# Rescheduling the Vector engine's low-limb subtractions within the modulation and normalisation loop

A Trainium2 kernel in raw Bass, reviewed for correctness before it was run.

## The reference

~~~python
import jax, jax.numpy as jnp
from jax import lax
import numpy as np
D_MODEL = 2048
BATCH = 1
SEQ = 512
DEPTH = 1
DEC_BATCH = 8
DEC_SEQ = 8
PAST_LEN = 2048
PAGE_SIZE = 128
A_WINDOWS = (128, 512, 2048)
A_DILATIONS = (1, 4, 16)
A_GROUPS = 3
A_HEADS = 8
A_HEAD_DIM = 128
A_WIDTH = A_HEADS * A_HEAD_DIM
A_QBLOCK = 128
ATT_SCALE = A_HEAD_DIM ** -0.5
SSM_D_INNER = D_MODEL
SSM_HEAD_DIM = 64
SSM_HEADS = SSM_D_INNER // SSM_HEAD_DIM
SSM_GROUPS = 8
SSM_D_STATE = 128
SSM_CONV_W = 4
SSM_CHUNK = 128
SSM_CONV_DIM = SSM_D_INNER + 2 * SSM_GROUPS * SSM_D_STATE
QKV_WIDTH = A_GROUPS * A_WIDTH
IN_SPLITS = (QKV_WIDTH, QKV_WIDTH, QKV_WIDTH, A_WIDTH, SSM_D_INNER, SSM_CONV_DIM, SSM_HEADS, D_MODEL, D_MODEL)
IN_WIDTH = sum(IN_SPLITS)
NORM_EPS = 1e-6
kernel_name = "hybrid_dilated_attn_ssd_step"
def _rmsnorm(x, g):
    xf = x.astype(jnp.float32)
    y = xf * lax.rsqrt(jnp.mean(xf * xf, axis=-1, keepdims=True) + NORM_EPS)
    return (y * g.astype(jnp.float32)).astype(x.dtype)
def _masked_softmax_lse(scores, mask):
    s = jnp.where(mask, scores, -jnp.inf)
    m = jnp.max(s, axis=-1, keepdims=True)
    e = jnp.exp(s - m)
    z = jnp.sum(e, axis=-1, keepdims=True)
    return e / z, (m + jnp.log(z))[..., 0]
def _dilated_attn_prompt(q, k, v, window, dilation):
    bsz, s, h, e = q.shape
    nk = window // dilation
    L = s // dilation
    qb = A_QBLOCK
    nb = -(-L // qb)
    lp = nb * qb
    def to_sub(t):
        return t.reshape(bsz, L, dilation, h, e).transpose(0, 2, 1, 3, 4)
    qs = jnp.pad(to_sub(q), ((0, 0), (0, 0), (0, lp - L), (0, 0), (0, 0))).reshape(bsz, dilation, nb, qb, h, e)
    kpad = ((0, 0), (0, 0), (nk, lp - L), (0, 0), (0, 0))
    ks = jnp.pad(to_sub(k), kpad)
    vs = jnp.pad(to_sub(v), kpad)
    kj = jnp.arange(qb + nk)
    idx = jnp.arange(nb)[:, None] * qb + kj[None, :]
    kb = ks[:, :, idx]
    vb = vs[:, :, idx]
    scores = jnp.einsum('bdnqhe,bdnkhe->bdnhqk', qs, kb, preferred_element_type=jnp.float32) * ATT_SCALE
    dist = jnp.arange(qb)[:, None] + nk - kj[None, :]
    key_sub = idx[:, None, :] - nk
    mask = (dist >= 0) & (dist <= nk) & (key_sub >= 0)
    p, lse = _masked_softmax_lse(scores, mask[None, None, :, None])
    o = jnp.einsum('bdnhqk,bdnkhe->bdnqhe', p.astype(vb.dtype), vb, preferred_element_type=jnp.float32)
    o = o.reshape(bsz, dilation, lp, h, e)[:, :, :L].transpose(0, 2, 1, 3, 4).reshape(bsz, s, h, e)
    lse = lse.transpose(0, 1, 2, 4, 3).reshape(bsz, dilation, lp, h)[:, :, :L]
    lse = lse.transpose(0, 2, 1, 3).reshape(bsz, s, h)
    return o, lse
def _dilated_attn_decode(q, k_new, v_new, kv_buf, window, dilation):
    wb = kv_buf.shape[1]
    t = q.shape[1]
    nk = window // dilation
    k_ctx = jnp.concatenate([kv_buf[:, :, 0], k_new], axis=1)
    v_ctx = jnp.concatenate([kv_buf[:, :, 1], v_new], axis=1)
    idx = wb + jnp.arange(t)[:, None] - jnp.arange(nk + 1)[None, :] * dilation
    valid = idx >= 0
    idxc = jnp.maximum(idx, 0)
    kg = k_ctx[:, idxc]
    vg = v_ctx[:, idxc]
    scores = jnp.einsum('bthe,btkhe->bthk', q, kg, preferred_element_type=jnp.float32) * ATT_SCALE
    p, lse = _masked_softmax_lse(scores, valid[None, :, None, :])
    o = jnp.einsum('bthk,btkhe->bthe', p.astype(vg.dtype), vg, preferred_element_type=jnp.float32)
    new_buf = jnp.concatenate([kv_buf, jnp.stack([k_new, v_new], axis=2)], axis=1)[:, t:]
    return o, lse, new_buf
def _ssd(xs, dt, a, bm, cm, h0):
    f32 = jnp.float32
    bsz, l, nh, p = xs.shape
    g, n = bm.shape[2], bm.shape[3]
    r = nh // g
    chunk = SSM_CHUNK if l % SSM_CHUNK == 0 else l
    nc = l // chunk
    xdt = (xs.astype(f32) * dt[..., None]).reshape(bsz, nc, chunk, g, r, p)
    bc = bm.astype(f32).reshape(bsz, nc, chunk, g, n)
    cc = cm.astype(f32).reshape(bsz, nc, chunk, g, n)
    da = (dt * a).reshape(bsz, nc, chunk, g, r).transpose(0, 3, 4, 1, 2)
    cs = jnp.cumsum(da, axis=-1)
    tri = jnp.tril(jnp.ones((chunk, chunk), dtype=bool))
    decay = jnp.exp(jnp.where(tri, cs[..., :, None] - cs[..., None, :], -jnp.inf))
    cb = jnp.einsum('bclgn,bcsgn->bgcls', cc, bc)
    y_diag = jnp.einsum('bgcls,bgrcls,bcsgrp->bclgrp', cb, decay, xdt)
    decay_states = jnp.exp(cs[..., -1:] - cs)
    states = jnp.einsum('bcsgn,bgrcs,bcsgrp->bcgrpn', bc, decay_states, xdt)
    states = jnp.concatenate([h0.astype(f32).reshape(bsz, 1, g, r, p, n), states], axis=1)
    cz = jnp.cumsum(jnp.pad(cs[..., -1], ((0, 0), (0, 0), (0, 0), (1, 0))), axis=-1)
    tri_c = jnp.tril(jnp.ones((nc + 1, nc + 1), dtype=bool))
    decay_chunk = jnp.exp(jnp.where(tri_c, cz[..., :, None] - cz[..., None, :], -jnp.inf))
    new_states = jnp.einsum('bgrzc,bcgrpn->bzgrpn', decay_chunk, states)
    y_off = jnp.einsum('bclgn,bcgrpn,bgrcl->bclgrp', cc, new_states[:, :-1], jnp.exp(cs))
    y = (y_diag + y_off).reshape(bsz, l, nh, p)
    final = new_states[:, -1].reshape(bsz, nh, p, n).astype(h0.dtype)
    return y, final
def _layer(x, c, kv_bufs, conv_state, ssm_state, decode,
           w_ada, b_ada, g_pre, g_post, w_in, conv_w, conv_b, dt_bias, a_log, d_skip, g_ssm, w_o_a, w_o_b, w_o):
    bsz, l, _ = x.shape
    mod = jax.nn.silu(c) @ w_ada + b_ada
    shift, scale, gate = jnp.split(mod, 3, axis=-1)
    h = _rmsnorm(x, g_pre) * (1 + scale[:, None]) + shift[:, None]
    proj = h @ w_in
    cuts = [int(i) for i in np.cumsum(IN_SPLITS)[:-1]]
    q, k, v, z_a, z_b, xbc, dt_raw, r_a, r_b = jnp.split(proj, cuts, axis=-1)
    q = q.reshape(bsz, l, A_GROUPS, A_HEADS, A_HEAD_DIM)
    k = k.reshape(bsz, l, A_GROUPS, A_HEADS, A_HEAD_DIM)
    v = v.reshape(bsz, l, A_GROUPS, A_HEADS, A_HEAD_DIM)
    outs, lses, new_bufs = [], [], []
    for gi in range(A_GROUPS):
        w, d = A_WINDOWS[gi], A_DILATIONS[gi]
        qg, kg, vg = q[:, :, gi], k[:, :, gi], v[:, :, gi]
        if decode:
            o, lse, nbuf = _dilated_attn_decode(qg, kg, vg, kv_bufs[gi], w, d)
        else:
            o, lse = _dilated_attn_prompt(qg, kg, vg, w, d)
            nbuf = jnp.stack([kg, vg], axis=2)[:, -min(w, l):]
        outs.append(o)
        lses.append(lse)
        new_bufs.append(nbuf)
    wts = jax.nn.softmax(jnp.stack(lses, axis=0), axis=0)
    o_a = jnp.sum(wts[..., None] * jnp.stack(outs, axis=0), axis=0)
    o_a = o_a.reshape(bsz, l, A_WIDTH).astype(x.dtype) * jax.nn.silu(z_a)
    p_a = o_a @ w_o_a
    ext = jnp.concatenate([conv_state, xbc], axis=1)
    conv = conv_b
    for kk in range(SSM_CONV_W):
        conv = conv + conv_w[kk] * ext[:, kk:kk + l]
    new_conv = ext[:, l:]
    xbc_act = jax.nn.silu(conv)
    xs, bm, cm = jnp.split(xbc_act, [SSM_D_INNER, SSM_D_INNER + SSM_GROUPS * SSM_D_STATE], axis=-1)
    xs = xs.reshape(bsz, l, SSM_HEADS, SSM_HEAD_DIM)
    bm = bm.reshape(bsz, l, SSM_GROUPS, SSM_D_STATE)
    cm = cm.reshape(bsz, l, SSM_GROUPS, SSM_D_STATE)
    dt = jax.nn.softplus(dt_raw.astype(jnp.float32) + dt_bias.astype(jnp.float32))
    a = -jnp.exp(a_log.astype(jnp.float32))
    y, new_ssm = _ssd(xs, dt, a, bm, cm, ssm_state)
    y = y + xs.astype(jnp.float32) * d_skip.astype(jnp.float32)[:, None]
    yg = y.reshape(bsz, l, SSM_D_INNER) * jax.nn.silu(z_b.astype(jnp.float32))
    yg = yg.reshape(bsz, l, SSM_GROUPS, SSM_D_INNER // SSM_GROUPS)
    yg = yg * lax.rsqrt(jnp.mean(yg * yg, axis=-1, keepdims=True) + NORM_EPS)
    yn = (yg.reshape(bsz, l, SSM_D_INNER) * g_ssm.astype(jnp.float32)).astype(x.dtype)
    p_b = yn @ w_o_b
    merged = jax.nn.sigmoid(r_a) * p_a + jax.nn.sigmoid(r_b) * p_b
    out = merged @ w_o
    y_out = x + gate[:, None] * _rmsnorm(out, g_post)
    return y_out, new_bufs, new_conv, new_ssm
def setup_inputs(seed: int = 0) -> dict:
    key = jax.random.key(seed)
    ks = jax.random.split(key, 24)
    f32 = jnp.float32
    def nrm(k, shape, s):
        return jax.random.normal(k, shape, f32) * s
    wb = [min(w, PAST_LEN) for w in A_WINDOWS]
    kv_shape = lambda n: (DEPTH, DEC_BATCH, n, 2, A_HEADS, A_HEAD_DIM)
    dt0 = jnp.exp(jax.random.uniform(ks[15], (DEPTH, SSM_HEADS), f32, np.log(1e-3), np.log(1e-1)))
    return {
        "x_prompt": nrm(ks[0], (BATCH, SEQ, D_MODEL), 1.0),
        "x_sample": nrm(ks[1], (DEC_BATCH, DEC_SEQ, D_MODEL), 1.0),
        "cache_a_w128": nrm(ks[2], kv_shape(wb[0]), 1.0),
        "cache_a_w512": nrm(ks[3], kv_shape(wb[1]), 1.0),
        "cache_a_w2048": nrm(ks[4], kv_shape(wb[2]), 1.0),
        "state_conv": nrm(ks[5], (DEPTH, DEC_BATCH, SSM_CONV_W - 1, SSM_CONV_DIM), 1.0),
        "state_ssm": nrm(ks[6], (DEPTH, DEC_BATCH, SSM_HEADS, SSM_HEAD_DIM, SSM_D_STATE), 0.1),
        "c_prompt": nrm(ks[7], (BATCH, D_MODEL), 1.0),
        "c_sample": nrm(ks[8], (DEC_BATCH, D_MODEL), 1.0),
        "w_ada": nrm(ks[9], (DEPTH, D_MODEL, 3 * D_MODEL), 0.2 * D_MODEL ** -0.5),
        "b_ada": nrm(ks[10], (DEPTH, 3 * D_MODEL), 0.01),
        "g_pre": 1.0 + nrm(ks[11], (DEPTH, D_MODEL), 0.05),
        "g_post": 1.0 + nrm(ks[12], (DEPTH, D_MODEL), 0.05),
        "w_in": nrm(ks[13], (DEPTH, D_MODEL, IN_WIDTH), D_MODEL ** -0.5),
        "conv_w": nrm(ks[14], (DEPTH, SSM_CONV_W, SSM_CONV_DIM), SSM_CONV_W ** -0.5),
        "conv_b": nrm(ks[16], (DEPTH, SSM_CONV_DIM), 0.01),
        "dt_bias": dt0 + jnp.log(-jnp.expm1(-dt0)),
        "a_log": jnp.log(jax.random.uniform(ks[17], (DEPTH, SSM_HEADS), f32, 1.0, 16.0)),
        "d_skip": 1.0 + nrm(ks[18], (DEPTH, SSM_HEADS), 0.05),
        "g_ssm": 1.0 + nrm(ks[19], (DEPTH, SSM_D_INNER), 0.05),
        "w_o_a": nrm(ks[20], (DEPTH, A_WIDTH, D_MODEL), A_WIDTH ** -0.5),
        "w_o_b": nrm(ks[21], (DEPTH, SSM_D_INNER, D_MODEL), SSM_D_INNER ** -0.5),
        "w_o": nrm(ks[22], (DEPTH, D_MODEL, D_MODEL), D_MODEL ** -0.5),
    }
def reference(x_prompt, x_sample, cache_a_w128, cache_a_w512, cache_a_w2048, state_conv, state_ssm,
              c_prompt, c_sample, w_ada, b_ada, g_pre, g_post, w_in, conv_w, conv_b, dt_bias, a_log,
              d_skip, g_ssm, w_o_a, w_o_b, w_o):
    y_prompt, y_sample = x_prompt, x_sample
    pk128, pk512, pk2048, pconv, pssm = [], [], [], [], []
    sk128, sk512, sk2048, sconv, sssm = [], [], [], [], []
    for i in range(DEPTH):
        lw = (w_ada[i], b_ada[i], g_pre[i], g_post[i], w_in[i], conv_w[i], conv_b[i], dt_bias[i], a_log[i],
              d_skip[i], g_ssm[i], w_o_a[i], w_o_b[i], w_o[i])
        b_p = x_prompt.shape[0]
        conv0 = jnp.zeros((b_p, SSM_CONV_W - 1, SSM_CONV_DIM), x_prompt.dtype)
        ssm0 = jnp.zeros((b_p, SSM_HEADS, SSM_HEAD_DIM, SSM_D_STATE), x_prompt.dtype)
        y_prompt, bufs_p, conv_p, ssm_p = _layer(y_prompt, c_prompt, None, conv0, ssm0, False, *lw)
        y_sample, bufs_s, conv_s, ssm_s = _layer(
            y_sample, c_sample, (cache_a_w128[i], cache_a_w512[i], cache_a_w2048[i]),
            state_conv[i], state_ssm[i], True, *lw)
        pk128.append(bufs_p[0]); pk512.append(bufs_p[1]); pk2048.append(bufs_p[2])
        pconv.append(conv_p); pssm.append(ssm_p)
        sk128.append(bufs_s[0]); sk512.append(bufs_s[1]); sk2048.append(bufs_s[2])
        sconv.append(conv_s); sssm.append(ssm_s)
    p_kv128, p_kv512, p_kv2048 = jnp.stack(pk128), jnp.stack(pk512), jnp.stack(pk2048)
    p_conv, p_ssm = jnp.stack(pconv), jnp.stack(pssm)
    s_kv128, s_kv512, s_kv2048 = jnp.stack(sk128), jnp.stack(sk512), jnp.stack(sk2048)
    s_conv, s_ssm = jnp.stack(sconv), jnp.stack(sssm)
    return (y_prompt, y_sample, p_kv128, p_kv512, p_kv2048, p_conv, p_ssm, s_kv128, s_kv512, s_kv2048, s_conv, s_ssm)
_drawn_inputs = setup_inputs
def setup_inputs(seed=0):
    import zlib
    import numpy as np
    out = dict(_drawn_inputs(seed))
    spreads = {}
    factors = {'g_post': 8.0, 'conv_b': 3.402, 'd_skip': 8.0, 'g_ssm': 8.0, 'w_o_a': 4.46}
    for name, (base, spread) in spreads.items():
        noise = np.random.default_rng([zlib.crc32(name.encode()), seed]).standard_normal(out[name].shape)
        drawn = base * np.exp(spread * noise) if base else spread * noise
        out[name] = __import__('jax').numpy.asarray(drawn.astype(out[name].dtype))
    for name, factor in factors.items():
        out[name] = (out[name] * factor).astype(out[name].dtype)
    return out
~~~

## The kernel before

This version passed the check below.

Parts that the change does not touch are left out, as marked.

~~~python
from contextlib import ExitStack
import concourse.bass as bass
from concourse import mybir
F32 = mybir.dt.float32
F32R = mybir.dt.float32r
ACT = mybir.ActivationFunctionType
ALU = mybir.AluOpType
AX = mybir.AxisListType.X
ds = bass.ds
P = 128
D = 2048
KT = D // P
SEQ = 512
NB = 8
NT = 8
SAMP = NB * NT
TOK = SEQ + SAMP
NSEQ = 1 + NB
GROUPS = ((128, 1), (512, 4), (2048, 16))
H = 8
E = 128
AW = H * E
QKV = 3 * AW
COL_K, COL_V, COL_ZA = QKV, 2 * QKV, 3 * QKV
COL_ZB = COL_ZA + AW
COL_XBC = COL_ZB + D
CONV = D + 2 * 8 * 128
COL_DT = COL_XBC + CONV
SH = 32
COL_R = COL_DT + SH
INW = COL_R + 2 * D
CW = 4
SG = 8
HALF = TOK // 2
BC = 256
EPS = 1e-6
SCALE = float(E) ** -0.5
SETS = [(2, c, (c,)) for c in range(8)] + [(1, c, (c, c + 4)) for c in range(4)] + [(0, 0, tuple(range(8)))]
NSETS = len(SETS)
# ... lines 40 to 69 left out
class Mem:
# ... lines 71 to 73 left out
    def sb(self, name, shape, dt=F32):
        return self.ctx.enter_context(self.nc.sbuf_tensor(name, shape, dt))
    def ps(self, name, shape=(P, 512)):
        return self.ctx.enter_context(self.nc.psum_tensor(name, list(shape), F32))
    def sem(self, name):
# ... lines 79 to 81 left out
        self.sems.append(self.nc.alloc_semaphore(name=name))
# ... lines 83 to 90 left out
UNITS = ([("q", g, h) for g in (2, 1, 0) for h in range(H)]
# ... lines 92 to 101 left out
NU = len(UNITS)
KINDS = [kind for kind, _, _ in UNITS]
UNIT = {unit: u for u, unit in enumerate(UNITS)}
NADA = 2 * KT
NGATE = KT
KA = AW // P
EARLY = (4, 12)
INSIDE = len(EARLY)
LAG = 6
STREAM = []
# ... lines 112 to 115 left out
ADA_SLOT = [s for s in range(NADA + INSIDE) if s not in EARLY]
SLOT_OF = {entry: NADA + i if i >= INSIDE else EARLY[i] for i, entry in enumerate(STREAM)}
ENTRY = {s: entry for entry, s in SLOT_OF.items()}
ENTRY.update({s: ("a", n) for n, s in enumerate(ADA_SLOT)})
SLOT, BEFORE, LOADS = [], [], []
_next = [0, 0]
PSLOTS = 4
# ... lines 123 to 138 left out
SLOT_THIRD = min(_s for _s in range(SLOT_OF["u", BLOCK0], len(SLOT)) if SLOT[_s] == 2)
THIRD_LAST = max(_s for _s in range(SLOT_OF["u", BLOCK0]) if SLOT[_s] == 2)
# ... lines 141 to 157 left out
STORED = [kind in "qkzrA" for kind in KINDS]
BY_CLASS = [kind in "qk" and g > 0 for kind, g, _ in UNITS]
STORES = [[sum(1 for v in range(u + 1) if v % 2 == c and STORED[v]) for u in range(NU)] for c in range(2)]
EVACS = [sum(1 for v in range(u + 1) if KINDS[v] not in "ABO") for u in range(NU)]
HEAD_ROWS = [u for u, kind in enumerate(KINDS) if kind in "kv"]
LAST_ROWS = [u for u, kind in enumerate(KINDS) if kind in "qkv"]
HEAD_DMAS = [{"k": 1, "v": 2}.get(kind, 0) for kind in KINDS]
LAST_DMAS = [{"q": 1, "k": 2, "v": 2}.get(kind, 0) for kind in KINDS]
HEAD_OUT = [16 * sum(HEAD_DMAS[:u + 1]) for u in range(NU)]
LAST_OUT = [16 * sum(LAST_DMAS[:u + 1]) for u in range(NU)]
DCHUNKS = [(s, c) for s in range(NSETS) for c in range(4)]
GRAINS = [(i, t) for i, (s, c) in enumerate(DCHUNKS) for t in SETS[s][2]]
FIRST = [min(n for n, (i, _) in enumerate(GRAINS) if i == j) for j in range(len(DCHUNKS))]
NGR = len(GRAINS)
NCH = len(DCHUNKS)
ATT0 = 61
PACE = 4
# ... lines 175 to 182 left out
SORDER = [(4, SEQ, SAMP)] + [(c, c * P, P) for c in range(4)]
BASE = [2 * (UNIT["x", g, 3] + 1) for g in range(SG)]
LAST_O = 21
SPLIT_OA, SPLIT_Y, SPLIT_M = KT, KT + KA, 2 * KT + KA
FIRST_LOW = {0: 0, A0: SPLIT_OA, B0: SPLIT_Y}
LAST_B = [k for j in range(KA) for k in (KA + j, j)]
OG = 4
FIN = (0, 4, 1, 2, 3)
LAST_PAIR = [(NU - 2, 4), (NU - 2, 0), (NU - 2, 1), (NU - 1, 4), (NU - 1, 0), (NU - 1, 1), (NU - 2, 2), (NU - 1, 2), (NU - 2, 3), (NU - 1, 3)]
# ... lines 192 to 200 left out
def phase_all(nc, A, S):
    with ExitStack() as ctx:
# ... lines 203 to 337 left out
        X, Y, Z = (ps_t, ps_w), ps_s[:, 0:512], ps_s[:, 512:1024]
# ... lines 339 to 1092 left out
        def _(pe):
# ... lines 1094 to 1108 left out
            def both_halves(u, k):
# ... lines 1110 to 1113 left out
                for part in range(2):
                    out = acc[c][0:cols, part, 0:HALF]
                    high, low = operand(u, k, slice(part * HALF, (part + 1) * HALF))
                    nc.tensor.matmul(out, wh[:, c, k, 0:cols], high, start=(k == 0), stop=False)
                    nc.tensor.matmul(out, wh[:, c, k, 0:cols], low, start=False, stop=False)
                    mm = nc.tensor.matmul(out, wl[:, c, k, 0:cols], high, start=False, stop=(k == last))
                return mm
# ... lines 1121 to 1141 left out
            for k in range(KT):
                modulation(2 * k)
                if k == 0:
                    vectors()
                for j in NORM_ORDER[k]:
                    if j >= 2 + LAG:
                        both_halves(1, j - 2 - LAG)
                feature_sums(2 * k)
                modulation(2 * k + 1)
                for j in NORM_ORDER[k]:
                    columns(j)
                    if j >= 2:
# ... lines 1154 to 1180 left out
            def both_limbs(u, half):
# ... lines 1182 to 1185 left out
                for k in range(KT):
                    high, low = operand(u, k, slice(half * HALF, (half + 1) * HALF))
                    nc.tensor.matmul(out, wh[:, c, k, 0:2 * SH], high, start=(k == 0), stop=False)
                    mm = nc.tensor.matmul(out, wh[:, c, k, 0:2 * SH], low, start=False, stop=(k == KT - 1))
                return mm
            def multiply(u, half):
# ... lines 1192 to 1215 left out
                for k in range(kt):
                    if half == 0 and 2 * k == kt:
                        pe.wait_ge(lo, 2 * u + 2)
                    high, low = operand(u, k, slice(half * HALF, (half + 1) * HALF))
                    nc.tensor.matmul(out, wh[:, c, k, 0:cols], high, start=(k == 0), stop=False)
                    nc.tensor.matmul(out, wh[:, c, k, 0:cols], low, start=False, stop=False)
                    mm = nc.tensor.matmul(out, wl[:, c, k, 0:cols], high, start=False, stop=(k == kt - 1))
                    if u == B0 - 1 and half == 1 and k < kt - 1:
# ... lines 1224 to 1351 left out
                    else:
                        pe.wait_ge(sn_a, 4 * g + (0, 1, 2, 2, 3)[i])
                    nc.tensor.matmul(Z[:, 0:256], Bt[:, i, :], xde, start=True, stop=True).then_inc(stt, 1)
            def states_new(g, k):
                pe.wait_ge(xe, 5 * g + 1)
                pe.wait_ge(bm, g + 1)
                if k == 0:
                    after(pe, rt, 2 * g)
                    if g == 0:
                        pe.wait_ge(dt_c, 4)
                else:
                    pe.wait_ge(sd, 7 * g + (0, 1, 5, 7)[k])
                j, half = k // 2, k % 2
                nc.tensor.matmul(Z, xds[:, 2 * j:2 * j + 2, :].rearrange("p h q -> p (h q)"),
                                 Bm[:, 4 * half:4 * half + 4, :].rearrange("p b n -> p (b n)"), start=True, stop=True).then_inc(sn_t, 1)
            def ssm(g, o):
                if o == 2:
                    after(pe, cb_m, 5 * g)
                    pe.wait_ge(ev_s, 16 * (g + 1))
                    if g == 0:
                        pe.wait_ge(os_g, 1)
                        pe.wait_ge(at_g, H)
                        pe.wait_ge(at_c, 8 * H)
                    for q in range(4):
                        mm = nc.tensor.transpose(X[1][0:27, q * P:(q + 1) * P], sel[:, q, :], ident[:, :])
                    mm.then_inc(sel_t, 1)
                    pe.wait_ge(xa_s, g + 1)
                for i in {2: (0,), 3: (1, 2), 4: (3, 4)}.get(o, ()):
                    columns_of(g, i)
                if o in (5, 7, 9, 11, 13):
                    products(g, (o - 5) // 2)
                if o in (8, 10, 14, 16):
                    states_new(g, (8, 10, 14, 16).index(o))
                if o in (7, 9, 11, 13, 15):
                    outputs(g, (o - 7) // 2)
                if o == 17:
                    pe.wait_ge(yd, 10 * g + 10)
                    pe.wait_ge(yz, 6 * g + 4)
                    pe.wait_ge(sd, 7 * g + 7)
                    for j in range(2):
                        mm = nc.tensor.transpose(Y[:, j * P:(j + 1) * P], St[:, j * P:(j + 1) * P], ident[:, :])
                    mm.then_inc(st_t, 1)
                if o == 18:
                    pe.wait_ge(ysum, g + 1)
                    pe.wait_ge(st_c, g + 1)
                    pe.wait_ge(sn_a, 4 * g + 4)
                    pe.wait_ge(const_in, 224)
                    for half, bank in enumerate((Y, Z)):
                        mm = nc.tensor.matmul(bank[:, 0:HALF], ones[:, :], ysq[:, 0, half * HALF:(half + 1) * HALF], start=True, stop=True)
                    mm.then_inc(ss_t, 1)
            def last_b():
                u = O0 - 1
                c = u % 2
                for k in LAST_B:
                    for part in range(2):
                        out = acc[c][:, part, 0:HALF]
                        high, low = operand(u, k, slice(part * HALF, (part + 1) * HALF))
                        nc.tensor.matmul(out, wh[:, c, k, :], high, start=(k == LAST_B[0]), stop=False)
                        nc.tensor.matmul(out, wh[:, c, k, :], low, start=False, stop=False)
                        mm = nc.tensor.matmul(out, wl[:, c, k, :], high, start=False, stop=(k == LAST_B[-1]))
                    if k < KA - 1:
                        mm.then_inc(y_free, 1)
                mm.then_inc(used, 1)
            def fold_samples(g):
                pe.wait_ge(o_s, g + 1)
                nc.tensor.matmul(o_bank(g, 4), fold[:, :], o_stage, start=True, stop=True).then_inc(o_f, 1)
            def out_steps(u, half):
                g, quad = (u - O0) // 4, (u - O0) % 4
                pe.wait_ge(lo, 2 * u + 1 + half)
                for kk in (2 * half, 2 * half + 1):
                    k = 4 * quad + kk
                    whk = wh[:, u % 2, 4 * kk:4 * kk + 4, :].rearrange("p a n -> p (a n)")
                    wlk = wl[:, u % 2, 4 * kk:4 * kk + 4, :].rearrange("p a n -> p (a n)")
                    if g == 0:
                        pe.wait_ge(a_lo, SPLIT_M + 2 * k + 2)
                    if k == 0 and g == 0:
                        pe.wait_ge(mr_d, 2 * (KT - 2) + 1)
                    if k == 0 and g == 1:
                        pe.wait_ge(mr_d, 2 * KT)
                    if k == 0 and g >= 2:
                        pe.wait_ge(sq_done, 5 + 5 * (g - 1))
                    nc.tensor.matmul(s_banks[g % 2], m_sample(k), whk, start=(k == 0), stop=False)
                    mm = nc.tensor.matmul(s_banks[g % 2], m_sample(k), wlk, start=False, stop=(k == KT - 1))
                    if k == KT - 1:
                        mm.then_inc(o_t, 1)
                    for t in range(4):
                        out, tok = o_bank(g, t), slice(t * P, (t + 1) * P)
                        older = 4 * g + t - 6
                        if k == 0 and older >= 0:
                            pe.wait_ge(sq_done, 5 + 5 * (older // 4) + older % 4 + 1)
                        nc.tensor.matmul(out, m_high(k)[:, tok], whk, start=(k == 0), stop=False)
                        nc.tensor.matmul(out, m_low(k)[:, tok], whk, start=False, stop=False)
                        mm = nc.tensor.matmul(out, m_high(k)[:, tok], wlk, start=False, stop=(k == KT - 1))
                        if k == KT - 1 and t < 3:
                            mm.then_inc(o_t, 1)
                    if k == 0 and g:
                        fold_samples(g - 1)
                if half == 1:
                    mm.then_inc(used, 1)
            def last_tile(u, t):
                g, quad = OG - 1, (u - O0) % 4
                for kk in range(4):
                    k = 4 * quad + kk
                    whk = wh[:, u % 2, 4 * kk:4 * kk + 4, :].rearrange("p a n -> p (a n)")
                    wlk = wl[:, u % 2, 4 * kk:4 * kk + 4, :].rearrange("p a n -> p (a n)")
                    if t == 4:
                        pe.wait_ge(lo, 2 * u + 1 + kk // 2)
                        nc.tensor.matmul(s_banks[g % 2], m_sample(k), whk, start=False, stop=False)
                        mm = nc.tensor.matmul(s_banks[g % 2], m_sample(k), wlk, start=False, stop=(k == KT - 1))
                    else:
                        out, tok = o_bank(g, t), slice(t * P, (t + 1) * P)
                        nc.tensor.matmul(out, m_high(k)[:, tok], whk, start=False, stop=False)
                        nc.tensor.matmul(out, m_low(k)[:, tok], whk, start=False, stop=False)
                        mm = nc.tensor.matmul(out, m_high(k)[:, tok], wlk, start=False, stop=(k == KT - 1))
                if t == 3:
                    mm.then_inc(used, 1)
                elif quad == 3:
                    mm.then_inc(o_t, 1)
            def last_pair():
                for u, t in LAST_PAIR:
                    last_tile(u, t)
                    if u == NU - 1 and t == 0:
                        fold_samples(OG - 1)
            for u in range(NU):
                if u == NU - 2:
                    last_pair()
                if u >= NU - 2:
                    continue
                if u >= INSIDE:
                    multiply(u, 0)
                if u and u - 1 in HEAD_ROWS:
                    token_rows(u - 1)
                attention(2 * u)
                if INSIDE < u <= INSIDE + NGATE and (u - INSIDE) % 4 == 0:
                    gate_rows((u - INSIDE) // 4 - 1)
                for g, o in ssm_steps(2 * u):
                    ssm(g, o)
                if u >= INSIDE:
                    multiply(u, 1)
                if u and u - 1 in LAST_ROWS:
                    sample_rows(u - 1)
                attention(2 * u + 1)
                for g, o in ssm_steps(2 * u + 1):
                    ssm(g, o)
                if INSIDE <= u < INSIDE + NGATE:
                    gate(u - INSIDE)
                if u == FOLD0 // 2:
                    pe.wait_ge(smp_c, len(LAST_ROWS))
                    fold_halves()
                if u == BLOCK0 + 4:
                    dt_columns()
        @block.vector
        def _(dve):
            TT, TS, TR = nc.vector.tensor_tensor, nc.vector.tensor_scalar, nc.vector.tensor_reduce
            STT, TC = nc.vector.scalar_tensor_tensor, nc.vector.tensor_copy
            dve.wait_ge(c_t, 1)
            nc.vector.memset(side[:, 14944:15456], 0.0).then_inc(set_up, 1)
            dve.wait_ge(set_up, 1)
            nc.vector.tensor_copy(c32[:, :, 0:NSEQ], ps_t[:, 0:KT * NSEQ].rearrange("p (k s) -> p k s", s=NSEQ)).then_inc(set_up, 1)
            TT(pick, ident[:, 0:NSEQ], ident[:, 32:32 + NSEQ], ALU.add).then_inc(set_up, 1)
            for q in (2, 3):
                dve.wait_ge(set_up, q + 1)
                TT(pick, pick, ident[:, 32 * q:32 * q + NSEQ], ALU.add).then_inc(set_up, 1)
            TT(fold[:, :], ident[:, 0:SAMP], ident[:, SAMP:P], ALU.add).then_inc(set_up, 1)
            dve.wait_ge(v_t, 1)
            TC(vec[:, 0:112], ps_w[:, 0:112]).then_inc(set_up, 1)
            TC(vec[:, 112:240], ps_w[:, 128:256]).then_inc(set_up, 1)
            dve.wait_ge(set_up, 8)
            TS(b1, vec[:, KT:2 * KT], 1.0, None, ALU.add).then_inc(set_up, 1)
            dve.wait_ge(set_up, 9)
            def partials(n):
                dve.wait_ge(ada_used, n + 1)
                if n >= 2:
                    dve.wait_ge(part_t, n - 1)
                nc.vector.tensor_copy(part[:, n % 2, :], ps_s[:, (n % 2) * 512:(n % 2) * 512 + P]).then_inc(part_c, 1)
            def modulate(n):
                k = n // 2
                dve.wait_ge(part_t, n + 1)
                src = ada_sums(n)
                if n % 2 == 0:
                    TS(mod[:, k, 0:NSEQ], src, vec[:, k:k + 1], None, ALU.add).then_inc(mod_done, 1)
                else:
                    TS(mod[:, k, NSEQ:2 * NSEQ], src, b1[:, k:k + 1], vec[:, 48 + k:49 + k], ALU.add, ALU.mult).then_inc(mod_done, 1)
            def low(k):
                dve.wait_ge(a_hi, k + 1)
                TT(hL[:, k, :], hF[:, k % 2, :], hH[:, k, :].bitcast(F32), ALU.subtract).then_inc(a_lo, 1)
            def normed(k):
                dve.wait_ge(mod_done, 2 * k + 2)
                dve.wait_ge(h_t, k + 1)
                hs = hF[:, k % 2, SEQ:TOK].rearrange("p (b t) -> p b t", t=NT)
                psm = ps_w[:, 0:SAMP].rearrange("p (b t) -> p b t", t=NT)
                TT(hs, psm, mod[:, k, NSEQ + 1:2 * NSEQ].unsqueeze(2).broadcast_to((P, NB, NT)), ALU.mult).then_inc(h_m, 1)
                TS(hF[:, k % 2, 0:SEQ], ps_t[:, :], mod[:, k, NSEQ:NSEQ + 1], mod[:, k, 0:1], ALU.mult, ALU.add)
                dve.wait_ge(h_m, k + 1)
                TT(hs, hs, mod[:, k, 1:NSEQ].unsqueeze(2).broadcast_to((P, NB, NT)), ALU.add).then_inc(h_f, 1)
                low(k)
            def scale_x(t):
                n = P if t < 4 else SAMP
                if t == 0:
                    dve.wait_ge(root_done, 2)
                    nc.vector.reciprocal(rstd[:, 0:4], root[:, 0:4]).then_inc(rstd_done, 1)
                    nc.vector.reciprocal(rstd[0:SAMP, 4:5], root[0:SAMP, 4:5]).then_inc(rstd_done, 1)
                    dve.wait_ge(rstd_done, 2)
                TS(x[0:n, t, :], x[0:n, t, :], rstd[0:n, t:t + 1], None, ALU.mult).then_inc(x_scaled, 1)
            for k in range(KT):
                partials(2 * k)
                modulate(2 * k)
                if 2 * k < 3:
                    scale_x(2 * k)
                partials(2 * k + 1)
                for j in NORM_ORDER[k]:
                    normed(j)
                modulate(2 * k + 1)
                if 2 * k + 1 < 3:
                    scale_x(2 * k + 1)
            normed(KT - 1)
            def gate_partials(g):
                dve.wait_ge(ada_used, NADA + 4 * g + 4)
                if g:
                    dve.wait_ge(part_t, NADA + g)
                nc.vector.tensor_copy(wide, ps_s[:, (g % 2) * 512:(g % 2) * 512 + 512]).then_inc(part_c, 1)
            def gate(g):
                cols = slice(512 * g, 512 * g + 512)
                dve.wait_ge(part_t, NADA + g + 1)
                if g == 0:
                    dve.wait_ge(const_in, 80)
                TT(grow[:, cols], ps_w[0:NSEQ, :], bgate[:, cols], ALU.add).then_inc(gate_d, 1)
            def key_grain(n):
                j, t = GRAINS[n]
                (s, c), first = DCHUNKS[j], FIRST[j] == n
                gi = SETS[s][0]
                if first:
                    dve.wait_ge(d_in[j % 2], 16 * (j // 2 + 1))
                if n == 0:
                    dve.wait_ge(q_in[0], 32)
                if j == 32 and first:
                    dve.wait_ge(q_in[1], 32)
                if j == 48 and first:
                    dve.wait_ge(q_in[0], 64)
                if n:
                    dve.wait_ge(d_sum, n)
                TT(prod.rearrange("p (r e) -> p r e", e=E), kd[:, j % 2, :].rearrange("p (r e) -> p r e", e=E),
                   qd[:, gi % 2, t, :].unsqueeze(1).broadcast_to((P, 16, E)), ALU.mult).then_inc(d_mul, 1)
                dve.wait_ge(d_mul, n + 1)
                TR(sc[:, t, gi, 16 * c:16 * c + 16], prod.rearrange("p (r e) -> p r e", e=E), AX, ALU.add).then_inc(d_sum, 1)
            def key_news(gi, a, x0):
                for x in range(2):
                    n, t = x0 + x, slice(4 * x, 4 * x + 4)
                    if n:
                        dve.wait_ge(n_sum, n)
                    TT(prod.rearrange("p (t r e) -> p t r e", t=4, r=4),
                       kd[:, 0, gi * 512:gi * 512 + 512].rearrange("p (r e) -> p r e", e=E).unsqueeze(1).broadcast_to((P, 4, 4, E)),
                       qn[:, a, t, :].unsqueeze(2).broadcast_to((P, 4, 4, E)), ALU.mult).then_inc(n_mul, 1)
                    dve.wait_ge(n_mul, n + 1)
                    TR(sn[:, t, gi, :], prod.rearrange("p (t r e) -> p t r e", t=4, r=4), AX, ALU.add).then_inc(n_sum, 1)
            def value_grain(n):
                j, t = GRAINS[n]
                (s, c), first = DCHUNKS[j], FIRST[j] == n
                gi = SETS[s][0]
                if first:
                    dve.wait_ge(d_in[j % 2], 16 * ((NCH + j) // 2 + 1))
                dve.wait_ge(d_sum, NGR + n)
                if n == 0:
                    dve.wait_ge(sm_e, NT)
                if n == FIRST[48]:
                    merge(1)
                TT(prod.rearrange("p (e r) -> p e r", r=64), kd[:, j % 2, :].rearrange("p (e r) -> p e r", r=64),
                   sc[:, t, gi, 0:64].unsqueeze(1).broadcast_to((P, 32, 64)), ALU.mult).then_inc(d_mul, 1)
                dve.wait_ge(d_mul, NGR + n + 1)
                TR(og[:, 0 if gi == 2 else 1, t, 32 * c:32 * c + 32], prod.rearrange("p (e r) -> p e r", r=64), AX,
                   ALU.add).then_inc(d_sum, 1)
            def merge(n):
                TT(og[:, 0, :, :], og[:, 0, :, :], og[:, 1, :, :], ALU.add).then_inc(o_add, 1)
                dve.wait_ge(o_add, n)
            def value_news(t):
                if t == 0:
                    dve.wait_ge(n_in, 64)
                    dve.wait_ge(o_add, 3)
                if t < NT:
                    dve.wait_ge(n_sum, 6 + t)
                    TT(prod[:, 0:1536].rearrange("p (e n) -> p e n", n=12),
                       kd[:, 0, 0:1536].rearrange("p (n e) -> p e n", n=12),
                       snf[:, t, :].unsqueeze(1).broadcast_to((P, E, 12)), ALU.mult).then_inc(n_mul, 1)
                    dve.wait_ge(n_mul, 7 + t)
                    TR(og[:, 1, t, :], prod[:, 0:1536].rearrange("p (e n) -> p e n", n=12), AX, ALU.add).then_inc(n_sum, 1)
                else:
                    dve.wait_ge(n_sum, 6 + NT)
                    merge(4)
                    dve.wait_ge(set_up, 6)
                    dve.sem_inc(o_add, 1)
            def softmax(half):
                if half == SOFT0:
                    dve.wait_ge(d_sum, NGR)
                    dve.wait_ge(const_in, 96)
                    TT(sc[:, :, :, 0:8], sc[:, :, :, 0:8], maskd[:, :, :, 0:8], ALU.add).then_inc(sm_m, 1)
                    nc.vector.memset(sc[:, :, :, 64:68], -1e30).then_inc(sm_m, 1)
                    dve.wait_ge(sm_m, 2)
                    TR(dst8[:, 1, :], sc.rearrange("p t g r -> p t (g r)"), AX, ALU.max).then_inc(sm_x, 1)
                if half == SOFT0 + 2:
                    dve.wait_ge(sm_x, 1)
                    dve.wait_ge(sm_w, 32)
                    TT(dst8[:, 5, :], dst8[:, 1, :], dst8[:, 4, :], ALU.max).then_inc(sm_m, 1)
                    dve.wait_ge(sm_m, 3)
                    TS(dst8[:, 0, :], dst8[:, 5, :], -SCALE, None, ALU.mult).then_inc(sm_x, 1)
                if half == NEWS0:
                    dve.wait_ge(d_sum, 2 * NGR)
                    merge(2)
                    dve.wait_ge(n_in, 32)
                    dve.wait_ge(nq_in, 64)
                    key_news(2, 0, 0)
                    key_news(1, 1, 2)
                if half == NEWS0 + 4:
                    dve.wait_ge(nq_in, 96)
                    key_news(0, 0, 4)
                    dve.wait_ge(n_sum, 6)
                    dve.wait_ge(d_mul, 2 * NGR)
                    TT(sn, sn, maskd[:, :, :, 8:12], ALU.add).then_inc(sm_m, 1)
                    nc.vector.tensor_copy(fin[:, 0, :], dst8[:, 2, :]).then_inc(sm_m, 1)
                    dve.wait_ge(sm_m, 5)
                    TR(fin[:, 1, :], snf, AX, ALU.max).then_inc(sm_m, 1)
                if half == NEWS0 + 7:
                    dve.wait_ge(sm_m, 6)
                    dve.wait_ge(sm_w, 64)
                    TT(fin[:, 7, :], fin[:, 1, :], fin[:, 5, :], ALU.max).then_inc(sm_m, 1)
                    dve.wait_ge(sm_m, 7)
                    TT(fin[:, 8, :], fin[:, 7, :], dst8[:, 5, :], ALU.max).then_inc(sm_m, 1)
                    TT(fin[:, 11, :], fin[:, 0, :], fin[:, 4, :], ALU.add).then_inc(sm_m, 1)
                    dve.wait_ge(sm_m, 9)
                    TS(fin[:, 3, :], fin[:, 8, :], -SCALE, None, ALU.mult).then_inc(sm_m, 1)
                    TT(fin[:, 9, :], dst8[:, 5, :], fin[:, 8, :], ALU.subtract).then_inc(sm_m, 1)
                    dve.wait_ge(sm_m, 11)
                    dve.sem_inc(sm_x, 1)
                if half == NEWS0 + 10:
                    dve.wait_ge(sm_w, 96)
                    dve.wait_ge(sm_e, 1 + 2 * NT)
                    TT(fin[:, 11, :], fin[:, 11, :], fin[:, 9, :], ALU.mult).then_inc(sm_m, 1)
                    TT(fin[:, 10, :], fin[:, 2, :], fin[:, 6, :], ALU.add).then_inc(sm_m, 1)
                    dve.wait_ge(sm_m, 13)
                    TT(fin[:, 11, :], fin[:, 11, :], fin[:, 10, :], ALU.add).then_inc(sm_m, 1)
                    dve.wait_ge(sm_m, 14)
                    nc.vector.reciprocal(fin[:, 10, :], fin[:, 11, :]).then_inc(sm_m, 1)
                    dve.wait_ge(sm_m, 15)
                    TT(fin[:, 9, :], fin[:, 9, :], fin[:, 10, :], ALU.mult).then_inc(sm_m, 1)
                    TT(snf, snf, fin[:, 10, :].unsqueeze(2).broadcast_to((P, NT, 12)), ALU.mult).then_inc(sm_m, 1)
                    dve.wait_ge(sm_m, 17)
                    TT(og[:, 0, :, :], og[:, 0, :, :], fin[:, 9, :].unsqueeze(2).broadcast_to((P, NT, E)), ALU.mult).then_inc(o_add, 1)
            def attention(half):
                if (h := head_of(half, 2)) is not None:
                    if h == 0:
                        dve.wait_ge(const_in, 96)
                    own = stats(h)[:, 0]
                    dve.wait_ge(at_e, 5 * h + 4)
                    for a in range(2):
                        TT(spread[:, 32 * a:32 * a + 32].rearrange("p (z x y) -> p z x y", z=2, x=4),
                           own[:, a].unsqueeze(2).broadcast_to((P, 2, 4, 4)),
                           kept[:, a, :].unsqueeze(1).unsqueeze(3).broadcast_to((P, 2, 4, 4)), ALU.mult).then_inc(ls_v, 1)
                if (h := head_of(half, 4)) is not None:
                    own, other = stats(h)[:, 0], stats(h)[:, 1]
                    dve.wait_ge(at_t, 2 * h + 1)
                    TT(spread.rearrange("p (a x y) -> p a x y", a=2, y=4), turned[:, 0:64].rearrange("p (a x y) -> p a x y", a=2, y=4),
                       kept.unsqueeze(2).broadcast_to((P, 2, 8, 4)), ALU.mult).then_inc(ls_v, 1)
                    dve.wait_ge(ls_v, 11 * h + 3)
                    TR(other.rearrange("p a z x -> p (a z x)"), spread.rearrange("p (x y) -> p x y", y=4), AX, ALU.add).then_inc(ls_v, 1)
                    dve.wait_ge(ls_v, 11 * h + 4)
                    TT(top, own[:, :, 0, :], other[:, :, 0, :], ALU.max).then_inc(ls_v, 1)
                    dve.wait_ge(ls_v, 11 * h + 5)
                    TT(share, stats(h)[:, :, :, 0, :], top.unsqueeze(1).broadcast_to((P, 2, 2, 4)), ALU.subtract).then_inc(ls_v, 1)
                if (h := head_of(half, 6)) is not None:
                    dve.wait_ge(at_e, 5 * h + 5)
                    TT(parts, share, stats(h)[:, :, :, 1, :], ALU.mult).then_inc(ls_v, 1)
                    dve.wait_ge(ls_v, 11 * h + 7)
                    TT(total, parts[:, 0], parts[:, 1], ALU.add).then_inc(ls_v, 1)
                    dve.wait_ge(ls_v, 11 * h + 8)
                    nc.vector.reciprocal(total, total).then_inc(ls_v, 1)
                    dve.wait_ge(ls_v, 11 * h + 9)
                    TT(weight, share[:, 0], total, ALU.mult).then_inc(ls_v, 1)
                    dve.wait_ge(ls_v, 11 * h + 10)
                    dve.wait_ge(at_c, 8 * h + 8)
                    TT(oU, oU, weight.rearrange("p a s -> p s a").unsqueeze(3).broadcast_to((P, 4, 2, E)), ALU.mult).then_inc(ls_v, 1)
                if (h := head_of(half, 8)) is not None:
                    dve.wait_ge(at_t, 2 * h + 2)
                    dve.wait_ge(za_in, 16 * h + 16)
                    TT(za, turned, za, ALU.mult).then_inc(at_g, 1)
                if at := step_of(half, 0):
                    h, r = at
                    n = 4 * h + r
                    own, lo = stats(h)[:, 0], 0 if r else P
                    if n == 0:
                        dve.wait_ge(const_in, 96)
                    dve.wait_ge(at_sc, n + 1)
                    after(dve, at_pt, n)
                    TT(prow[:, lo:2 * P], ps_s[:, lo:2 * P], mprompt[:, lo:2 * P], ALU.add).then_inc(at_m, 1)
                    TT(prow[:, 2 * P:4 * P], ps_s[:, 2 * P:4 * P], mprompt[:, P:3 * P], ALU.add).then_inc(at_m, 1)
                    dve.wait_ge(at_m, 5 * n + 2)
                    nc.vector.reduce_max(own[:, 0, 0, r:r + 1], prow[:, lo:2 * P], AX).then_inc(at_m, 1)
                    nc.vector.reduce_max(own[:, 1, 0, r:r + 1], prow[:, 2 * P:4 * P], AX).then_inc(at_m, 1)
                    dve.wait_ge(at_m, 5 * n + 4)
                    TS(neg_max, own[:, :, 0, r], -SCALE, None, ALU.mult).then_inc(at_m, 1)
            def gated():
                dve.wait_ge(fold_t, 1)
                dve.wait_ge(zd_in, 16)
                TT(oS.rearrange("p (h b t) -> p h b t", h=H, b=NB),
                   ps_t[:, :].rearrange("p (t b h) -> p h b t", t=NT, b=NB),
                   zd.rearrange("p (h b t) -> p h b t", h=H, b=NB), ALU.mult).then_inc(os_g, 1)
            def dt_part(half):
                u = UNIT["t", 0, 0]
                if half == 2 * BLOCK0 + 5:
                    dve.wait_ge(const_in, 224)
                    dve.wait_ge(evac, EVACS[u])
                    dve.wait_ge(dt_r, 1)
                    STT(dr, dt_raw, hv[:, 0:1], dt_rest, ALU.add, ALU.add).then_inc(dt_d, 1)
                    dve.wait_ge(dt_d, 1)
# ... lines 1764 to 2070 left out
NORM_ORDER = [[], [], [0, 1]] + [[k - 1] for k in range(3, KT)]
NAMES = ("x_prompt", "x_sample", "cache_a_w128", "cache_a_w512", "cache_a_w2048", "state_ssm",
         "c_prompt", "c_sample", "b_ada", "g_pre", "g_post", "conv_w", "conv_b", "dt_bias", "a_log",
         "g_ssm")
OUTS = (("y_prompt", (1, SEQ, D)), ("y_sample", (NB, NT, D)),
# ... lines 2076 to 2079 left out
def build(nc, A):
    S = {"gate": nc.dram_tensor("gate", (NSEQ, D), F32).ap(),
         "projT": nc.dram_tensor("projT", (INW, TOK), F32).ap(),
         "csT": nc.dram_tensor("csT", (SH, TOK), F32).ap(),
         "ynT": nc.dram_tensor("ynT", (D, TOK), F32).ap(),
         "maT": nc.dram_tensor("maT", (D, TOK), F32).ap(),
         "oaT": nc.dram_tensor("oaT", (AW, TOK), F32).ap(),
         "kvtok": nc.dram_tensor("kvtok", (SEQ, QKV), F32).ap(),
         "rows": nc.dram_tensor("rows", (3, NB * H, 3, NT, E), F32).ap()}
# ... lines 2089 to 2119 left out
def kernel(**inputs):
# ... lines 2121 to 2131 left out
    for name, a in arrays.items():
        A[name[3:]] = nc.dram_tensor(name, a.shape, mybir.dt.from_np(a.dtype), kind="ExternalInput").ap()
    for name, shape in OUTS:
        A[name] = nc.dram_tensor(f"out_{name}", shape, F32, kind="ExternalOutput").ap()
# ... lines 2136 to 2139 left out
~~~

## The change

The Vector engine computes the low limb of each normalised block as `hF - hH`, but only after the Scalar engine has produced the rounded high limb `hH`. Done straight after `normed(k)`, that subtraction leaves the Vector engine waiting for the other engine's round trip. The change takes `low` out of `normed` and issues it one trip later, after `partials(2 * k)`, so that other Vector work covers the wait. The last two blocks are finished explicitly after the loop.

~~~diff
--- before.py
+++ after.py
@@ -1543,9 +1543,8 @@
                 TT(hs, psm, mod[:, k, NSEQ + 1:2 * NSEQ].unsqueeze(2).broadcast_to((P, NB, NT)), ALU.mult).then_inc(h_m, 1)
                 TS(hF[:, k % 2, 0:SEQ], ps_t[:, :], mod[:, k, NSEQ:NSEQ + 1], mod[:, k, 0:1], ALU.mult, ALU.add)
                 dve.wait_ge(h_m, k + 1)
                 TT(hs, hs, mod[:, k, 1:NSEQ].unsqueeze(2).broadcast_to((P, NB, NT)), ALU.add).then_inc(h_f, 1)
-                low(k)
             def scale_x(t):
                 n = P if t < 4 else SAMP
                 if t == 0:
                     dve.wait_ge(root_done, 2)
@@ -1554,8 +1553,11 @@
                     dve.wait_ge(rstd_done, 2)
                 TS(x[0:n, t, :], x[0:n, t, :], rstd[0:n, t:t + 1], None, ALU.mult).then_inc(x_scaled, 1)
             for k in range(KT):
                 partials(2 * k)
+                if k:
+                    for j in NORM_ORDER[k - 1]:
+                        low(j)
                 modulate(2 * k)
                 if 2 * k < 3:
                     scale_x(2 * k)
                 partials(2 * k + 1)
@@ -1563,9 +1565,12 @@
                     normed(j)
                 modulate(2 * k + 1)
                 if 2 * k + 1 < 3:
                     scale_x(2 * k + 1)
+            for j in NORM_ORDER[KT - 1]:
+                low(j)
             normed(KT - 1)
+            low(KT - 1)
             def gate_partials(g):
                 dve.wait_ge(ada_used, NADA + 4 * g + 4)
                 if g:
                     dve.wait_ge(part_t, NADA + g)
~~~

## The check

The check is the build for the chip, then a run in the instruction-level simulator with its race detector on. The run must end, and the outputs must be finite and agree with the reference within bounds. The ways it can end:

A. it passes
B. a data race: two accesses to the same memory (SBUF, PSUM or DRAM) that nothing orders, a PSUM bank conflict among them
C. a semaphore race: a wait that different increments can meet, or an increment or clear that is not ordered with a wait and can change what the wait sees
D. deadlock or hang: instructions wait on each other for ever, whether the build finds the cycle, the simulator stops, or the run times out
E. NaN or inf turns up in an output or on the way
F. wrong values: finite, but they differ from the reference by more than the check allows
G. a read of memory that was never written or still holds another tile's data, or an access out of bounds
H. the build refuses the kernel: no space, an operand or instruction that the hardware rules do not allow, or a check of the builder such as low-precision accumulation
I. the chip stops the program with an error

## The review, before the run

**Coverage and order of `low`.** `NORM_ORDER` is `[[], [], [0, 1]]` followed by `[k-1]` for k = 3..15.
- Trips 1 and 2 issue no `low`, and trip 3 issues `low(0)` and `low(1)`.
- Trip k from 4 to 15 issues `low(k-2)`, so trip 15 issues `low(13)`.
- The tail issues `low(14)`, `normed(15)`, `low(15)`.

That is 16 calls in ascending order. `a_lo` still reaches 16 and its n-th increment still belongs to block n-1. Later thresholds that start from `SPLIT_OA = KT` are unaffected.

**RAW on `hF` and `hH`.** `low(k)` keeps `dve.wait_ge(a_hi, k + 1)`. The Scalar engine raises `a_hi` only after consuming the `hF` that `h_f` announces. The dependence is unchanged.

**Reuse of the two `hF` slots.** `normed(k+2)` overwrites the slot that `low(k)` and the Scalar engine read.
- Scalar reader: `low(k)` must still precede `normed(k+2)` in Vector program order, because its `a_hi` wait protects that read. In trip k, `low(k-2)` reads slot (k-2)%2 and `normed(k-1)` then writes the other slot. Trip 3 runs `low(0)` and `low(1)` before `normed(2)`. The tail's `low(14)` reads slot 0 and `normed(15)` writes slot 1. All hold.
- Vector reader, general case: `normed(k+2)` waits for `mod_done >= 2k+6`, which means `modulate(2k+5)` at the end of trip k+2. `low(k)` is earlier in that trip for k ≥ 2. For k = 1, `low(1)` is in trip 3 and `normed(3)` needs `mod_done >= 8`, which is `modulate(7)` at the end of trip 3. For k = 13, `normed(15)` needs 32, after `low(13)`.
- Exception, block 0: `low(0)` now sits in trip 3, and `normed(2)` in the same trip waits only for `mod_done >= 6`, met by `modulate(5)` of trip 2. The old code had `low(0)` before that increment. Now `low(1)`, `modulate(6)` and `partials(7)` lie between read and overwrite, and no visible wait names a Vector increment after `low(0)`.

**That exception is the least trusted place.** It is a write after read on one in-order engine. The Trainium skill's "PSUM — Partial Sum Buffer" page calls the Vector queue strict FIFO. The same-engine hazard measured on its "VectorE: DVE Perf Modes" page is read-after-write, not this one. Values are therefore safe, and three instructions separate the pair. A strict detector could still object, and the author does guard such reuse elsewhere with `if n: dve.wait_ge(d_sum, n)` before rewriting `prod`. `modulate(6)` raises `mod_done` to 7 before `normed(2)`, and `h_t >= 3` may carry further ordering from the unshown `columns(2)`.

**Deadlock.** In trip 3 the Tensor engine issues `modulation(6)`, `feature_sums(6)`, `modulation(7)` and `columns(2)`. Unit 0's first product presumably follows, needing `a_lo >= 1`.
- `low(0)` needs only `partials(6)`, which needs `ada_used >= 7` from `modulation(6)`, and `a_hi`, which follows `h_f`. Nothing loops back.
- In later trips the product on block k-3 needs `low(k-3)`, issued a trip earlier.
- Unit 1's products lag by six more blocks.
- At the end `low(14)` precedes the `h_t >= 16` wait, so a product on block 14 issued before `columns(15)` cannot block.
- A hidden `a_lo` wait inside `columns(1)` would deadlock. `h_f` is the natural guard there.

**`hL`, PSUM, shapes.** `hL[:, k, :]` is a separate slot per block, written later than before and announced by the same `a_lo`. `low` touches no PSUM, so bank ordering is unchanged. Operands, dtypes and arithmetic are identical, so numerics cannot move. `hF` and `hH` are written before every `low`.

**Semaphore ownership.** `low(15)` remains the last `a_lo` increment of this phase, directly after `normed(15)`, so increments by later phases are ordered as before.

Chances: A 0.62, B 0.28, C 0.02, D 0.04, E 0.01, F 0.01, G 0.01, H 0.005, I 0.005.

Forecast: A

## The result

The version failed with a data race.

~~~text
RaceCondition: Single-core race (core 0)
WRITE(ev) without proper synchronization with prior op READ(ev) which is DVE instruction #34, but this WRITE is only synchronized with DVE instructions through #33.
Prior Instruction I-28865 : DVE TensorTensor wait:S[a_hi]>=1 out=[dt.float32r@act_set+9216:[[18432, 128], [1, 576]]] in=[dt.float32@ev_set:[[1152, 128], [1, 576]], dt.float32@act_set:[[18432, 128], [1, 576]]] op=AluOpType.subtract  update:S[a_lo]++1
Current Instruction I-28875 : DVE TensorTensor wait:S[h_t]>=3 out=[dt.float32@ev_set+512:[[1152, 128], [1, 64]]] in=[dt.float32@ps_w_set:[[512, 128], [1, 64]], dt.float32@side_set+14638:[[18432, 128], [1, 8], [0, 8]]] op=AluOpType.mult  update:S[h_m]++1
~~~

## The repair

A later version passed the same check. Against the failing version:

~~~diff
--- before.py
+++ after.py
@@ -1532,18 +1532,19 @@
                     TS(mod[:, k, 0:NSEQ], src, vec[:, k:k + 1], None, ALU.add).then_inc(mod_done, 1)
                 else:
                     TS(mod[:, k, NSEQ:2 * NSEQ], src, b1[:, k:k + 1], vec[:, 48 + k:49 + k], ALU.add, ALU.mult).then_inc(mod_done, 1)
             def low(k):
                 dve.wait_ge(a_hi, k + 1)
                 TT(hL[:, k, :], hF[:, k % 2, :], hH[:, k, :].bitcast(F32), ALU.subtract).then_inc(a_lo, 1)
             def normed(k):
                 dve.wait_ge(mod_done, 2 * k + 2)
                 dve.wait_ge(h_t, k + 1)
+                after(dve, a_lo, k - 1)
                 hs = hF[:, k % 2, SEQ:TOK].rearrange("p (b t) -> p b t", t=NT)
                 psm = ps_w[:, 0:SAMP].rearrange("p (b t) -> p b t", t=NT)
                 TT(hs, psm, mod[:, k, NSEQ + 1:2 * NSEQ].unsqueeze(2).broadcast_to((P, NB, NT)), ALU.mult).then_inc(h_m, 1)
                 TS(hF[:, k % 2, 0:SEQ], ps_t[:, :], mod[:, k, NSEQ:NSEQ + 1], mod[:, k, 0:1], ALU.mult, ALU.add)
                 dve.wait_ge(h_m, k + 1)
                 TT(hs, hs, mod[:, k, 1:NSEQ].unsqueeze(2).broadcast_to((P, NB, NT)), ALU.add).then_inc(h_f, 1)
             def scale_x(t):
                 n = P if t < 4 else SAMP
                 if t == 0:
~~~

## Why

The fault is the move of `low(0)` past the only Vector increment that `normed(2)` waits for before its first write. `hF` has two slots, so `normed(2)` rewrites the slot that `low(0)` reads. The message shows this. The prior subtraction waits for `S[a_hi]>=1`, which is `low(0)`, and reads 576 columns from `ev_set`. The current instruction waits for `S[h_t]>=3`, which is `normed(2)`, and writes 64 columns at `ev_set+512`. That write is the first `TT(hs, psm, ...)`.

The instruction numbers can be counted from the code, leaving out waits and counting from 1.
- Set-up is 1 to 9.
- Trip 0 is 10 to 17: two `partials`, two `modulate`, two reciprocals and two scalings.
- Trip 1 is 18 to 22: `partials(2)`, `modulate(2)`, one scaling, `partials(3)`, `modulate(3)`.
- Trip 2 is 23 to 32: `partials(4)`, `modulate(4)`, `partials(5)`, three instructions each for `normed(0)` and `normed(1)`, then `modulate(5)`.
- Trip 3 starts with `partials(6)` as 33 and `low(0)` as 34.

The message names 34 as the read and 33 as the last instruction the write is ordered after.

`normed(2)` has two waits before its first write. `dve.wait_ge(mod_done, 2 * k + 2)` asks for 6, which `modulate(5)` supplies; that reaches 32. `dve.wait_ge(h_t, k + 1)` asks for 3, raised by the Tensor engine's `columns(2)`. In trip 3 that engine issues `feature_sums(6)` before `columns(2)`. If `feature_sums(6)` waits for the copy that `partials(6)` makes, `h_t` carries the order up to 33. So does the earlier Vector wait in `modulate(6)`, for `part_t` at 7, if `feature_sums(6)` raises it. The bodies of both helpers are left out, so these paths are inferred, but the number 33 fits them exactly. `low(0)` comes one instruction too late to be covered.

Before the change, `low(0)` ran inside `normed(0)` in trip 2, ahead of `modulate(5)`, so the wait for 6 covered it.

Block 0 is the only exposed block. `normed(k)` waits for `modulate(2k+1)`. For k = 3, `low(1)` runs in trip 3 before `modulate(7)`. For k from 4 to 15, `low(k-2)` runs in trip k, also before `modulate(2k+1)`. `NORM_ORDER[2]` packs blocks 0 and 1 together, so the deferral puts `low(0)` in trip 3, past `modulate(5)`. The second write of `normed(2)`, the `TS` into columns 0 to 511, comes after the same two waits. The message does not name it.

The repair is the single line `after(dve, a_lo, k - 1)` in `normed`. The helper's body is left out; its other calls suggest a wait that is skipped for counts of zero or less. `low(k-2)` makes increment number k-1 of `a_lo`, so for k = 2 the wait is for 1, which is `low(0)` finished. It orders the write after the read's own completion. It is therefore real ordering and does not merely hide the pair from the detector. It adds no deadlock, since for k of 2 or more `low(k-2)` precedes `normed(k)` in the Vector queue. By the count above the line is needed only at k = 2; for later blocks `mod_done` already covers it.

The deferral of `low`, the tail after the loop and the rest of the change stay as they were, and the repaired version passed. They have nothing to do with the failure beyond the new place of `low(0)`.

## On a chip

Harm on a chip is unlikely, but this was not run. The skill's "PSUM — Partial Sum Buffer" page calls the Vector queue strict FIFO, and by the code three Vector instructions stand between the read and the overwrite. The same-engine hazard measured on its "VectorE: DVE Perf Modes" page is a read after a write, removed by one intervening Vector instruction; a write after a read is not measured there.

## The review in hindsight

The review found the exact pair: `low(0)` against `normed(2)`, with the wait for 6 met by `modulate(5)` and "no visible wait names a Vector increment after `low(0)`". It put this at 0.28 and chose A.

The step that went wrong is the weighing after that: "Values are therefore safe, and three instructions separate the pair." That answers a question about values, while the check runs a race detector. The evidence that program order alone is not relied on was already quoted: `if n: dve.wait_ge(d_sum, n)` guards the same kind of reuse, on the same engine, in code that passed.

Two comforts were not worked out. "`modulate(6)` raises `mod_done` to 7" orders nothing, because the wait asks for 6. "`h_t >= 3` may carry further ordering" could be bounded from visible lines. The review itself listed the Tensor order as `modulation(6)`, `feature_sums(6)`, `modulation(7)`, `columns(2)`. The latest Vector result these would naturally consume is that of `partials(6)`, and the diff places `low(0)` right after it. The bodies left out kept this from being certain, but it pointed to B.

The slot, coverage and deadlock arguments were sound.

## What to carry to other kernels

When a compute instruction is moved later on its engine, list the buffers it reads, find the next writer of each, and check that a wait there names an increment made by the moved instruction itself, by a later compute instruction of the same in-order compute engine, or by something that waited for one of these, or, where the writer is on the same engine, that an explicit drain stands between. A wait satisfied at a lower count orders nothing that comes later, even if the semaphore has risen further by then. Do this for the first trips on their own, since an irregular start can expose one block while every steady trip is covered. This race detector wants such an order even between two instructions of the Vector engine.
